# A change to a kernel

A Trainium2 kernel in raw Bass. Each change is traced through the code before it is run; then its result is given, and at the end why.

## The inputs

From the reference program:

~~~python
D_MODEL = 1024
BATCH = 1
SEQ = 256
DEPTH = 2
D_A = 512
CONV_WIDTH = 3
H_B = 4
DK_B = 128
DV_B = 128
D_BK = H_B * DK_B
D_BV = H_B * DV_B
HGRN_CHUNK = 16
G_C = 4
GC_CH = 128
D_C = G_C * GC_CH
SGU_CHUNK = 128
D_FF = 2816
N_EXPERTS = 8
TOP_K = 2
D_FF_EXPERT = 2816
N_DENSE = (DEPTH + 1) // 2
N_MOE = DEPTH // 2
N_IN = 3 * D_A + 2 * D_BK + 2 * D_BV + 2 * D_C + 3 * D_MODEL
EPS = 1e-6
LB_FLOOR = 1e-30
kernel_name = "hybrid_conv_hgrn2_gmlp_moe_adaln"
_drawn_inputs = setup_inputs
def setup_inputs(seed: int = 0) -> dict:
    key = jax.random.key(seed)
    ks = jax.random.split(key, 32)
    f32 = jnp.float32
    def nrm(k, shape, scale):
        return jax.random.normal(k, shape, f32) * scale
    return {
        "x": nrm(ks[0], (BATCH, SEQ, D_MODEL), 1.0),
        "c": nrm(ks[1], (BATCH, D_MODEL), 1.0),
        "ada_w": nrm(ks[2], (DEPTH, D_MODEL, 6 * D_MODEL), D_MODEL ** -0.5),
        "ada_b": nrm(ks[3], (DEPTH, 6 * D_MODEL), 0.02),
        "norm_mix_w": 1.0 + nrm(ks[4], (DEPTH, D_MODEL), 0.02),
        "norm_ffn_w": 1.0 + nrm(ks[5], (DEPTH, D_MODEL), 0.02),
        "w_in": nrm(ks[6], (DEPTH, D_MODEL, N_IN), D_MODEL ** -0.5),
        "conv_w": nrm(ks[7], (DEPTH, CONV_WIDTH, D_A), CONV_WIDTH ** -0.5),
        "hgrn_lb_logits": nrm(ks[8], (DEPTH, D_BK), 0.5),
        "hgrn_norm_w": 1.0 + nrm(ks[9], (DEPTH, D_BV), 0.02),
        "sgu_norm_w": 1.0 + nrm(ks[10], (DEPTH, D_C), 0.02),
        "sgu_w": nrm(ks[11], (DEPTH, G_C, SGU_CHUNK, SGU_CHUNK), SGU_CHUNK ** -0.5),
        "sgu_b": 1.0 + nrm(ks[12], (DEPTH, G_C, SGU_CHUNK), 0.1),
        "w_br_a": nrm(ks[13], (DEPTH, D_A, D_MODEL), D_A ** -0.5),
        "w_br_b": nrm(ks[14], (DEPTH, D_BV, D_MODEL), D_BV ** -0.5),
        "w_br_c": nrm(ks[15], (DEPTH, D_C, D_MODEL), D_C ** -0.5),
        "w_o": nrm(ks[16], (DEPTH, D_MODEL, D_MODEL), D_MODEL ** -0.5),
        "ffn_w1": nrm(ks[17], (N_DENSE, D_MODEL, D_FF), D_MODEL ** -0.5),
        "ffn_w3": nrm(ks[18], (N_DENSE, D_MODEL, D_FF), D_MODEL ** -0.5),
        "ffn_w2": nrm(ks[19], (N_DENSE, D_FF, D_MODEL), D_FF ** -0.5),
        "moe_router_w": nrm(ks[20], (N_MOE, D_MODEL, N_EXPERTS), D_MODEL ** -0.5),
        "moe_router_b": nrm(ks[21], (N_MOE, N_EXPERTS), 0.01),
        "moe_w1": nrm(ks[22], (N_MOE, N_EXPERTS, D_MODEL, D_FF_EXPERT), D_MODEL ** -0.5),
        "moe_w3": nrm(ks[23], (N_MOE, N_EXPERTS, D_MODEL, D_FF_EXPERT), D_MODEL ** -0.5),
        "moe_w2": nrm(ks[24], (N_MOE, N_EXPERTS, D_FF_EXPERT, D_MODEL), D_FF_EXPERT ** -0.5),
        "final_norm_w": 1.0 + nrm(ks[25], (D_MODEL,), 0.02),
    }
def setup_inputs(seed=0):
    import zlib
    import numpy as np
    out = dict(_drawn_inputs(seed))
    spreads = {}
    factors = {'hgrn_lb_logits': 3.821,
     'hgrn_norm_w': 14.009,
     'sgu_norm_w': 17.71,
     'moe_router_b': 33.455,
     'final_norm_w': 7.944,
     'norm_ffn_w': 3.29}
    for name, (base, spread) in spreads.items():
        noise = np.random.default_rng([zlib.crc32(name.encode()), seed]).standard_normal(out[name].shape)
        drawn = base * np.exp(spread * noise) if base else spread * noise
        out[name] = __import__('jax').numpy.asarray(drawn.astype(out[name].dtype))
    for name, factor in factors.items():
        out[name] = (out[name] * factor).astype(out[name].dtype)
    return out
~~~

## The kernel

This version passes the check below. Parts that the changes do not touch are left out, as marked.

~~~python
from contextlib import ExitStack
import concourse.bass as bass
from concourse import mybir
P = 128
F32 = mybir.dt.float32
F32R = mybir.dt.float32r
I32 = mybir.dt.int32
U32 = mybir.dt.uint32
U8 = mybir.dt.uint8
ALU = mybir.AluOpType
ACT = mybir.ActivationFunctionType
AX_X = mybir.AxisListType.X
T = 256
TT = T // P
D = 1024
KD = D // P
HB = 4
FF = 2816
NF = FF // P
NE = 8
# ... lines 21 to 23 left out
NLEV = 9
# ... lines 25 to 114 left out
EVENTS = event_plan()
UNIT_AT = {k: n for n, (k, _) in enumerate(UNITS)}
EVENT_AT = {k: n for n, (k, _) in enumerate(EVENTS)}
# ... lines 118 to 120 left out
    for key, _ in UNITS:
# ... lines 122 to 125 left out
        elif kind in ("i", "v", "ffn", "gatea", "gateb", "gatec", "ya", "yb", "yc"):
            used += (2 if kind[0] == "y" else 4) if key[-1] % 2 == 0 else 0
            signal[key] = ("used", used, used)
        elif kind in HEAD_GROUPS or kind == "wo":
# ... lines 130 to 201 left out
ZERO_AT = {SPLIT_POS[FILL_FROM + 2 * n]: b for n, b in enumerate(ZERO_BLOCKS)}
# ... lines 203 to 205 left out
def program(nc, x, c, ada_w, ada_b, norm_mix_w, norm_ffn_w, w_in, conv_w, lb_logits, hgrn_norm_w,
# ... lines 207 to 209 left out
    with ExitStack() as ctx:
        def sb(name, shape, dt=F32):
            return ctx.enter_context(nc.sbuf_tensor(name, shape, dt))
        def sem(name):
            return ctx.enter_context(nc.semaphore(name))
# ... lines 215 to 217 left out
        Y_BANKS = [psA[2 * ((EVENT_AT["gather0"] + 1) % 2) + j] for j in range(2)]
        raw = sb("raw", [P, RAW, PIECE])
        split = sb("split", [P, SPL, 2, PIECE], F32R)
        yS = sb("yS", [P, 2, HB, T], F32R)
        with ExitStack() as dense:
            hS = dense.enter_context(nc.sbuf_tensor("hS", [P, 2, KD, T], F32R))
            merged = dense.enter_context(nc.sbuf_tensor("merged", [P, KD, T], F32))
        hidE = sb("hidE", [P, 2, NF, CAP], F32R)
        sb("spare", [P, 3 * KD * T - 2 * NF * CAP])
        xE = yS[:, :, :, :].rearrange("p a b t -> p a (b t)").rearrange("p a (k s) -> p a k s", k=KD)
# ... lines 228 to 230 left out
        with ExitStack() as ffn:
            hid_hi = ffn.enter_context(nc.sbuf_tensor("hid_hi", [P, NF + 2, T], F32R))
            hid_16 = ffn.enter_context(nc.sbuf_tensor("hid_16", [P, 16, T], F32R))
# ... lines 234 to 239 stand in the diff
        mod = sb("mod", [P, DEPTH, 48])
        wm = sb("wm", [P, DEPTH, 2, KD])
        cact = sb("cact", [P, KD])
        lbs = sb("lbs", [P, DEPTH, 3, HB])
        ident = sb("ident", [P, P])
# ... lines 245 to 251 left out
        iotas = sb("iotas", [P, 2, P], I32)
# ... lines 253 to 261 left out
        rows = sb("rows", [P, 2, 4])
# ... lines 263 to 270 left out
        picked = sb("picked", [P, REX, NE * JEX])
        FB, KB, QB, GB, QT, KT, ITOK, AB, AC, AH = (work[:, j, :] for j in range(10))
        VTOK, UB, GS, YB, OSQ, OSD = AB, AC, KB, FB, KT, QT
        hid_lo = [hid_16[:, f, :] for f in range(16)] \
            + [yS[:, f // HB, f % HB, :] for f in range(NF - 16)]
        xrow = sig[:, :, :].rearrange("p a b -> p (a b)").rearrange("p (t d) -> p t d", t=TT)
        stackA = merged[:, 0, 0:P]
        stackB = merged[:, 1, 0:P]
        stackC = merged[:, 2, 0:P]
        wrow = AC.rearrange("p (l g s) -> p l g s", l=DEPTH, g=HB)
        def whole(n):
            return work[:, (0, 1, 2, 6)[n], :]
        htok = work[:, 0:2, :]
        oacc = work[:, 4:6, :]
        ye = work[:, 6, :]
        scf = sc[:, :, :, :].rearrange("p a b c -> p (a b c)")
        gwT = scf[:, 0:T]
        sel = scf[:, 2 * T:2 * T + 4 * CAP].rearrange("p (a t s) -> p a t s", a=2, t=TT)
        ada1 = work[:, 9, :]
        scale_acc = work[:, 3, :]
        norm_acc = {s: merged[:, 4 * n:4 * n + 4, :].rearrange("p a b -> p (a b)") for n, s in enumerate(NORM_SUMS[:2])}
        factor = work[:, 3, 0:T].rearrange("p (t m) -> p t m", t=TT)
        g2bc = work[:, 7, :]
        g2col = work[:, 8, :]
        fwbc = adacc[:, :]
        xrow1 = work[:, 9, :]
        yg = work[:, 0:4, :]
# ... lines 298 to 302 left out
        s_fw = sem("finalw_loaded")
        s_out = sem("out_stored")
# ... lines 305 to 311 stand in the diff
        s_mpc = sem("mod_piece_used")
        s_whole = [sem(f"whole_piece_{n}_loaded") for n in range(4)]
# ... lines 314 to 324 left out
        s_ev = sem("event_ready")
# ... lines 326 to 333 left out
        s_h = sem("h_low_ready")
# ... lines 335 to 337 left out
        s_qk = sem("level_operands_ready")
# ... lines 339 to 343 left out
        s_yl = sem("branch_input_low")
        s_mh = sem("merged_high")
        s_ml = sem("merged_low")
        s_mg = sem("merged_ready")
        s_mt = sem("merged_rows_turned")
        s_sel = sem("selection_ready")
        s_gw = sem("g2_columns_ready")
        s_fr = sem("final_reciprocal")
        s_items = sem("items_ready")
        s_prob = sem("top2_prob_ready")
# ... lines 354 to 377 left out
        s_sct = sem("scatter_results")
        s_add = sem("scatter_added")
# ... lines 380 to 385 stand in the diff
        stacks = [
            (stackA[ADA_B:ADA_B + 96, :], ada_b.rearrange("l (r p) -> (l r) p", p=P)),
# ... lines 388 to 394 left out
        more_small = [
            (wrow.rearrange("p l g s -> p (l g) s"), sgu_w.rearrange("l g t s -> t (l g) s")),
            (sgub[:, :, :, :].rearrange("p l g t -> p (l g t)"),
             sgu_b.rearrange("(a l) g t -> a (l g t)", a=1).to_broadcast([P, DEPTH * HB * P])),
            (rtw[:, :, :], router_w[0].rearrange("(k p) e -> p k e", p=P)),
            (rtb[:, :], router_b.to_broadcast([P, NE])),
        ]
        @block.sync
        def _(sp):
# ... lines 404 to 417 left out
            for pos, (_, name, l, row, col, cols) in enumerate(PIECES):
# ... lines 419 to 431 left out
                if pos == MORE_AT:
                    for dst, more in more_small:
                        sp.dma_start(dst, more).then_inc(s_more, 16)
                if pos in ZERO_AT:
                    sp.wait_ge(s_sc, 2)
                    table, row = ZERO_AT[pos]
                    sp.dma_start({"x": xrows, "y": yrows}[table][row:row + P, :], scf[:, 0:D]).then_inc(s_fill, 16)
# ... lines 439 to 492 left out
        def _(pool):
            step = 0
            def link(ins):
                nonlocal step
                step += 1
                ins.then_inc(s_pool, 1)
                pool.wait_ge(s_pool, step)
            pool.memset(ones[:, :], 1.0).then_inc(s_const, 1)
            link(pool.memset(ident[:, :], 0.0))
            pool.affine_select(out=ident[:, :], in_=ident[:, :], compare_op=ALU.not_equal, fill=1.0, base=0,
                               pattern=[[-1, P]], channel_multiplier=1).then_inc(s_const, 1)
            pool.iota(iotas[:, 0, :], pattern=[[0, P]], base=0, channel_multiplier=1).then_inc(s_const, 1)
            pool.iota(iotas[:, 1, :], pattern=[[1, P]], base=0, channel_multiplier=0).then_inc(s_const, 1)
            link(pool.memset(tri[:, :], 1.0))
            pool.affine_select(out=tri[:, :], in_=tri[:, :], compare_op=ALU.is_ge, fill=0.0, base=0,
# ... lines 508 to 513 left out
                      allow_small_or_imprecise_dtypes=True).then_inc(s_const, 1)
            pool.iota(ov[:, 1, :], pattern=[[CAP, JEX], [0, NE]], base=CAP, channel_multiplier=0,
                      allow_small_or_imprecise_dtypes=True).then_inc(s_const, 1)
# ... lines 517 to 524 stand in the diff
            pool.wait_ge(s_ev, EVENT_AT[("ada", 9)] + 1)
            pool.dma_start(fwbc, final_norm_w.rearrange("(a d) -> a d", a=1).to_broadcast([P, D])).then_inc(s_fw, 16)
            pool.wait_ge(s_idx, 1)
# ... lines 528 to 552 left out
        def _(pe):
# ... lines 554 to 570 left out
            def mm(o, a, b, start, stop):
                return pe.matmul(o, a, b, start=start, stop=stop, skip_group_check=True)
# ... lines 573 to 578 left out
            def tile(o, w, k, cols, first, end, x=None):
                for wp, hp in PASSES:
                    last = mm(o, w[wp][:, cols:cols + P], (x or hS)[:, hp, k, :], first and (wp, hp) == PASSES[0],
                              end and (wp, hp) == PASSES[-1])
                return last
            def project(key, chunk=None):
                for j in range(2):
                    bank = open_unit(key(j))
                    for q in range(2):
                        w = next_split()
                        order = [(m, kk) for m in range(2) for kk in range(4)]
                        if chunk and j == 0:
                            order = [(m, kk) for kk in range(4) for m in range(2)]
                        for m, kk in order:
                            if chunk and j == 0 and m == 0:
                                chunk(4 * q + kk)
                            last = tile(bank[:, m * T:(m + 1) * T], w, 4 * q + kk, kk * 256 + m * P,
# ... lines 596 to 609 stand in the diff
                    if q % 2:
                        yield q // 2
            def half_rows(banks, nq, x):
                for q in range(nq):
                    w = next_split()
                    for tt in range(TT):
                        for kk in range(2):
                            for wp, hp in ((0, 0), (1, 0), (0, 1)):
                                last = mm(banks[tt][:, :], x[:, hp, 2 * q + kk, tt * P:(tt + 1) * P],
                                          w[wp][:, kk * 512:(kk + 1) * 512], (q, kk, wp, hp) == (0, 0, 0, 0),
                                          (q, kk, hp) == (nq - 1, 1, 1))
                    last.then_inc(s_used, 1)
            def turn_merged(l, i, bank):
# ... lines 623 to 625 left out
                for m in range(2):
                    col = (2 * i + m) % 4 * P
                    for tt in range(TT):
                        row = merged[:, 4 * (i // 2) + 2 * tt:4 * (i // 2) + 2 * tt + 2, :].rearrange("p a b -> p (a b)")
                        last = pe.transpose(bank[:, m * T + tt * P:m * T + (tt + 1) * P], row[:, col:col + P], ident[:, :])
                last.then_inc(s_mt, 1)
            def stat_pair(bank, count, j):
# ... lines 633 to 636 left out
                if j == 3:
                    last.then_inc(s_ev, 1)
# ... lines 639 to 642 left out
            def ada_sum(s, bank=None, ks=range(KD)):
# ... lines 644 to 649 left out
                if ks[-1] == KD - 1:
                    last.then_inc(s_unit if s in NORM_SUMS else s_ev, 1)
# ... lines 652 to 665 left out
            def half_section(s, h):
# ... lines 667 to 674 left out
                last.then_inc(s_half if s else s_ev, 1)
# ... lines 676 to 678 left out
            def row_factors(bank):
# ... lines 680 to 682 left out
                last.then_inc(s_ev, 1)
            def start_units():
# ... lines 685 to 701 left out
                pe.wait_ge(s_eD, emptied(EVENTS, EVENT_AT["half", 0], "D"))
                fill(psA[2 * (EVENT_AT["half", 0] % 2)], FILL_LOWER)
                for n, key in enumerate(keys):
                    w = next_split()
                    for m in range(2):
                        for kk in range(4):
                            if n == 0 and m == 0:
                                pe.wait_ge(s_h, kk + 1)
                            last = tile(banks[n][:, m * T:(m + 1) * T], w, 4 + kk, kk * 256 + m * P, False, kk == 3)
                    last.then_inc(s_used, 1)
            def level(l, j):
                if j == 0:
                    pe.wait_ge(s_uD, emptied(UNITS, UNIT_AT[(l, "q", 1)], "D"))
# ... lines 715 to 726 stand in the diff
                banks = open_event((l, "sgu"))
                for g in range(HB):
                    for tt in range(TT):
                        col = (g % 2) * T + tt * P
                        last = mm(banks[g // 2][:, col:col + P], VTOK[:, tt * 512 + g * P:tt * 512 + (g + 1) * P],
                                  wT[:, l, g, :], True, True)
                last.then_inc(s_ev, 1)
            def attend(l):
                pe.wait_ge(s_eD, emptied(EVENTS, EVENT_AT[(l, "lev", NLEV - 1)], "D"))
                pe.wait_ge(s_uA, emptied(UNITS, UNIT_AT[(l, "i", 1)], "A"))
                banks = open_event((l, "o"))
                for h in range(HB):
                    v0, v1 = (ITOK[:, tt * 512 + h * P:tt * 512 + (h + 1) * P] for tt in range(TT))
                    col = (h % 2) * T
# ... lines 741 to 747 stand in the diff
                banks = open_event((l, "ostat"))
                for j in range(2):
                    last = mm(banks[j][:, :], ones[:, :], OSQ[:, j * 512:(j + 1) * 512], True, True)
                last.then_inc(s_ev, 1)
            def mixer(l):
                if l == 0:
# ... lines 754 to 764 left out
                    pe.wait_ge(s_h, KD)
                def chunk(k):
                    pe.wait_ge(s_h, 2 * KD * l + k + 1)
                lev = 0
                if l == 0:
                    turn_gating()
                for g in HEAD_GROUPS:
# ... lines 772 to 778 stand in the diff
                            level(l, lev)
                            lev += 1
                        if (g, j) == ("u", 0):
# ... lines 782 to 785 left out
                for n, b in enumerate(BRANCHES):
                    for hh in range(2):
                        half_rows([open_unit((l, "gate" + b, 2 * hh + tt)) for tt in range(TT)], 4, hS)
# ... lines 789 to 821 left out
            def dense_ffn():
                for pair in range(NF // 2):
                    banks = [open_unit(("ffn", 2 * pair + m)) for m in range(2)]
                    for which in range(2):
                        for q in range(2):
# ... lines 827 to 832 left out
                            for m, kk in order:
                                k = 4 * q + kk
                                if pair == 0 and which == 0 and m == 0:
                                    pe.wait_ge(s_h, KD + k + 1)
# ... lines 837 to 860 left out
                for j in range(4):
                    if j == 3:
                        stat, _ = open_event((1, "norm1"))
                    for f, w in zip(range(BANKWISE, NF), ws):
                        if j == 3:
                            down(f, w, (6,))
                            last = down(f, w, (7,))
                            last.then_inc(s_used if f < NF - 1 else s_ev, 1)
                        else:
                            last = down(f, w, (2 * j, 2 * j + 1))
                    if j < 3:
                        last.then_inc(s_dn if j % 2 == 0 else s_ev, 1)
# ... lines 873 to 888 left out
            pe.transpose(open_unit("c")[:, 0:KD], stackC[0:KD, :], ident[0:KD, 0:KD]).then_inc(s_unit, 1)
# ... lines 890 to 902 left out
            pe.transpose(bank[:, NA_ROWS:NA_ROWS + NB_ROWS], stackB[0:NB_ROWS, :],
                         ident[0:NB_ROWS, 0:NB_ROWS]).then_inc(s_unit, 1)
# ... lines 905 to 934 left out
            mm(bank[:, 2 * NE:3 * NE], ones[:, :], route[:, 0, NE:2 * NE], False, True).then_inc(s_unit, 1)
# ... lines 936 to 969 left out
            with pe.Fori(0, n_items) as i:
# ... lines 971 to 985 left out
                def tokens(xs, k):
# ... lines 987 to 1038 left out
        def _(act):
            step = [0]
            def link(ins):
                step[0] += 1
                ins.then_inc(s_a, 1)
                act.wait_ge(s_a, step[0])
            split_now = [0]
            def high_parts(upto):
                for n in range(split_now[0], min(upto, NSPLIT)):
# ... lines 1048 to 1051 left out
                    copy(split[:, n % SPL, 0, :], raw[:, pos % RAW, :]).then_inc(s_hi, 1)
# ... lines 1053 to 1064 left out
            def event(key):
                n = EVENT_AT[key]
                act.wait_ge(s_ev, n + 1)
                return psA[2 * (n % 2)], psA[2 * (n % 2) + 1]
            def copy(o, i):
                return act.activation(o, i, ACT.Copy)
            act.dma_start(stackC[0:KD, :], c.rearrange("b (r p) -> (b r) p", p=P)).then_inc(s_c, 16)
            for dst, src in stacks:
                act.dma_start(dst, src).then_inc(s_small, 16)
# ... lines 1074 to 1076 left out
            for j in range(4):
                copy(xT[:, 2 * j:2 * j + 2, :].rearrange("p a b -> p (a b)"), unit(("x", j))[:, :]).then_inc(s_uA, 1)
            copy(vecs[:, :], unit(("vec", 0))[:, 0:NA_ROWS + NB_ROWS]).then_inc(s_uA, 1)
# ... lines 1080 to 1086 left out
            def start_norm():
                std(vst[:, 2:4], vst[:, 0:2], D).then_inc(s_rms, 1)
                bank, _ = event((0, "norm1"))
                copy(rstd[:, :], bank[:, 0:T]).then_inc(s_eA, 1)
                for h in range(2):
                    high_parts(h)
                    act.wait_ge(s_eD, emptied(EVENTS, EVENT_AT["half", h], "D"))
                    for k in range(4 * h, 4 * h + 4):
                        act.wait_ge(s_xr, k + 1)
                        ins = act.activation(hS[:, 0, k, :] if h else merged[:, k, :], merged[:, k, :], ACT.Identity,
                                             bias=mod[:, 0, k:k + 1])
                        if k % 2:
                            ins.then_inc(s_hh if h else s_hf, 2 if h else 1)
# ... lines 1100 to 1104 left out
            def norm(l, second):
# ... lines 1106 to 1109 left out
                for j in range(4):
# ... lines 1111 to 1115 left out
                    elif l:
                        act.wait_ge(s_eD, emptied(EVENTS, EVENT_AT[f"down{j // 2}"], "D"))
# ... lines 1118 to 1122 left out
                for k in range(KD):
# ... lines 1124 to 1126 left out
                    dst = merged[:, k, :] if experts else hS[:, 0, k, :]
                    ins = act.activation(dst, merged[:, k, :], ACT.Identity, bias=mod[:, l, sh:sh + 1])
                    ins.then_inc(s_hh, 1)
            def half(buf, j):
                return buf[:, j * 512:(j + 1) * 512]
            def branch_high(l, n):
                act.wait_ge(s_y, 3 * l + n + 1)
                src = {"a": AH, "c": UB, "b": YB}[BRANCHES[n]]
                copy(yS[:, 0, :, :].rearrange("p a b -> p (a b)"), src).then_inc(s_yh, 1)
            def mixer(l):
# ... lines 1137 to 1140 left out
                for g in HEAD_GROUPS:
                    for j in range(2):
# ... lines 1143 to 1145 left out
                        if g == "f":
                            act.activation(half(FB, j), bank[:, :], ACT.Sigmoid)
                            act.activation(half(KB, j), bank[:, :], ACT.Sigmoid, scale=-1.0).then_inc(s_uA, 1)
                        elif g in ("q", "g"):
                            act.activation(sig[:, j, :], bank[:, :], ACT.Sigmoid).then_inc(s_sig, 1)
                        elif g == "v":
                            link(act.activation(sig[:, 2 + j, :], bank[:, :], ACT.Square, accum_out=vst[:, j:j + 1]))
                            std(vst[:, 2 + j:3 + j], vst[:, j:j + 1], 512).then_inc(s_vst, 1)
                        else:
                            if g == "u" and j == 0:
                                act.wait_ge(s_y, 3 * l + 1)
                            copy(half({"ab": AB, "ac": AC, "i": ITOK, "u": UB}[g], j), bank[:, :]).then_inc(s_uA, 1)
                        if (g, j) == ("u", 1):
                            branch_high(l, 0)
                        if (g, j) == ("g", 0):
                            banks = event((l, "ostat"))
                            std(half(OSD, 0), banks[0][:, :], P)
                            std(half(OSD, 1), banks[1][:, :], P).then_inc(s_eA, 1)
                        if (g, j) == ("u", 0):
                            banks = event((l, "o"))
                            act.activation(half(OSQ, 0), banks[0][:, :], ACT.Square)
                            act.activation(half(OSQ, 1), banks[1][:, :], ACT.Square).then_inc(s_osq, 1)
                spares = [psA[2 * (EVENT_AT[e] % 2) + 1] for e in (("ada", 6 * l + 4), (l, "norm2"))]
                def merged_high(i):
                    act.wait_ge(s_mt, 4 * l + i + 1)
                    copy(hS[:, 0, 2 * i:2 * i + 2, :].rearrange("p a b -> p (a b)"), spares[i % 2][:, :]).then_inc(s_mh, 1)
# ... lines 1172 to 1193 left out
            def ffn_high(f):
                act.wait_ge(s_uD, emptied(UNITS, UNIT_AT[("ffn", f)], "D"))
                copy(hid_hi[:, f, :], sig[:, f % 4, T:2 * T]).then_inc(s_fhi, 1)
# ... lines 1197 to 1204 left out
            def item_high(i, n):
# ... lines 1206 to 1210 left out
                copy(split[:, (NSPLIT + n) % SPL, 0, :], raw[:, pos % RAW, :]).then_inc(s_hi, 1)
            def rows_out(key, dst, j):
                copy(dst[:, j // 2, (j % 2) * 512:(j % 2 + 1) * 512], unit((key, j))[:, :]).then_inc(s_uA, 1)
# ... lines 1214 to 1219 left out
            for j in range(2):
                copy(g2bc[:, j * 512:(j + 1) * 512], unit(("g2", j))[:, :]).then_inc(s_uA, 1)
            item_high(0, 1)
            def tokens(bank, j):
                copy(xE[:, 0, 4 * j:4 * j + 4, :].rearrange("p a b -> p (a b)"), bank[:, 0:4 * CAP]).then_inc(s_xhi, 1)
# ... lines 1225 to 1266 left out
            copy(gwT[0:CAP, :], psU[0][0:CAP, 0:T]).then_inc(s_gate, 1)
            for tt in range(TT):
                act.wait_ge(s_add, 2 * tt + 2)
                act.activation(work[:, 8 + tt, :], oacc[:, tt, :], ACT.Square, accum_out=vst[:, tt:tt + 1]).then_inc(s_a, 1)
# ... lines 1271 to 1274 left out
        def _(dve):
            step = [0]
            def link(ins):
                step[0] += 1
                ins.then_inc(s_v, 1)
            def settle():
                dve.wait_ge(s_v, step[0])
            split_now = [0]
            def low_parts(upto):
                for n in range(split_now[0], min(upto, NSPLIT)):
                    dve.wait_ge(s_hi, n + 1)
                    TTN(split[:, n % SPL, 1, :], raw[:, SPLIT_POS[n] % RAW, :],
                        split[:, n % SPL, 0, :].bitcast(F32), ALU.subtract).then_inc(s_lo, 1)
# ... lines 1288 to 1301 left out
            def event(key):
                n = EVENT_AT[key]
                dve.wait_ge(s_ev, n + 1)
                return psA[2 * (n % 2)], psA[2 * (n % 2) + 1]
# ... lines 1306 to 1327 stand in the diff
            TTN(cact[:, :], cact[:, :], unit("c")[:, 0:KD], ALU.mult).then_inc(s_uD, 1)
            link(dve.memset(lbs[:, 0, 1, :], 1.0))
# ... lines 1330 to 1339 left out
            def product(s, k):
# ... lines 1341 to 1351 left out
                else:
                    dve.wait_ge(s_afree, n)
                    STT(acc, raw[:, pos % RAW, :], cact[:, k:k + 1], acc, ALU.mult, ALU.add).then_inc(s_afree, 1)
            def modulate(s):
                l, part = s // 6, s % 6
# ... lines 1357 to 1360 left out
                dst = mod[:, l, 8 * part:8 * part + 8]
                TTN(dst, bank[:, 0:KD], vecs[:, ADA_B + 8 * s:ADA_B + 8 * s + 8],
                    ALU.add).then_inc(s_uD if unit_sum else s_eD, 1)
                if part in (1, 4):
# ... lines 1365 to 1367 left out
                    else:
                        dve.wait_ge(s_eD, emptied(EVENTS, EVENT_AT[("ada", s)], "D"))
                    w = BV + (NFFN if second else NMIX) + KD * l
                    STT(wm[:, l, second, :], dst, 1.0, vecs[:, w:w + KD], ALU.add, ALU.mult).then_inc(s_mod, 1)
# ... lines 1372 to 1379 left out
            def norm(l, second):
# ... lines 1381 to 1385 left out
                dve.wait_ge(s_eA, emptied(EVENTS, EVENT_AT[(l, "norm2" if second else "norm1")], "A"))
# ... lines 1387 to 1398 left out
            def start_products(ns):
                for n in ns:
# ... lines 1401 to 1404 left out
                    for kk in range(2):
# ... lines 1406 to 1411 left out
                        else:
                            settle()
                            STT(acc, src, by, acc, ALU.mult, ALU.add).then_inc(s_afree, 1)
            def modulate_half(s, h):
# ... lines 1416 to 1420 left out
                dst = mod[:, 0, 8 * s + 4 * h:8 * s + 4 * h + 4]
                sums = bank[:, 0:4 * WIDE].rearrange("p (m r) -> p m r", r=WIDE)[:, :, 0]
                TTN(dst, sums, vecs[:, ADA_B + 8 * s + 4 * h:ADA_B + 8 * s + 4 * h + 4], ALU.add).then_inc(s_v if s else s_eD, 1)
                if s:
# ... lines 1425 to 1427 left out
                    STT(wm[:, 0, 0, 4 * h:4 * h + 4], dst, 1.0, vecs[:, w:w + 4], ALU.add, ALU.mult).then_inc(s_mod, 1)
# ... lines 1429 to 1433 left out
            def start_norm():
                start_products(range(2))
                dve.wait_ge(s_uA, 5)
                TTN(lbs[:, 1, 1, :], vecs[:, LB_ROW + HB:LB_ROW + 2 * HB], vecs[:, LB_ROW:LB_ROW + HB],
                    ALU.subtract).then_inc(s_lbsig, 1)
# ... lines 1439 to 1447 left out
                dve.wait_ge(s_eA, emptied(EVENTS, EVENT_AT[(0, "norm1")], "A"))
# ... lines 1449 to 1460 left out
                for k in (0, 2):
                    dve.wait_ge(s_hh, k + 2)
                    TTN(hS[:, 1, k:k + 2, :].rearrange("p a b -> p (a b)"), merged[:, k:k + 2, :].rearrange("p a b -> p (a b)"),
                        hS[:, 0, k:k + 2, :].rearrange("p a b -> p (a b)").bitcast(F32), ALU.subtract).then_inc(s_h, 2)
            def norm_low(l, second, k):
# ... lines 1466 to 1468 left out
                STT(hS[:, 1, k, :], merged[:, k, :], mod[:, l, sh:sh + 1], hS[:, 0, k, :].bitcast(F32),
                    ALU.add, ALU.subtract).then_inc(s_h, 1)
            def half(buf, j):
                return buf[:, j * 512:(j + 1) * 512]
            def prepare(l, j):
                h = 2 ** (j - 1)
                F, G, q, k, qt, kt = (b.rearrange("p (n c h) -> p n c h", c=2, h=h) for b in (FB, GB, QB, KB, QT, KT))
# ... lines 1476 to 1490 stand in the diff
                else:
                    link(TTN(G[:, :, 0, :], G[:, :, 0, :], F[:, :, 1, h - 1:h].to_broadcast([P, n, h]), ALU.mult))
                settle()
                dve.wait_ge(s_qk, l * (NLEV - 1) + j)
                link(TTN(F[:, :, 1, :], F[:, :, 1, :], F[:, :, 0, h - 1:h].to_broadcast([P, n, h]), ALU.mult))
            def keep_scores(l, j):
# ... lines 1497 to 1502 left out
                else:
                    dve.wait_ge(s_eD, emptied(EVENTS, EVENT_AT[(l, "lev", j - 1)], "D"))
# ... lines 1505 to 1513 stand in the diff
                dve.wait_ge(s_sig, SIG0[l] + {"q": 0, "g": 2}[g] + j + 1)
                TTN(half(dst, j), sig[:, j, :], bank[:, :], ALU.mult).then_inc(s_uD, 1)
            SIG0 = [0, 4 + NF]
            def turn_gating():
                for l in range(DEPTH):
                    bank = unit(("wt", l))
                    for g in range(HB):
                        ins = TTN(wT[:, l, g, :], bank[:, g * P:(g + 1) * P], tri[:, :], ALU.mult)
                    ins.then_inc(s_uD, 1)
            def mixer(l):
# ... lines 1524 to 1534 left out
                link(dve.memset(GB, 1.0))
                for h in range(HB):
                    if h % 2 == 0:
                        lows_beside((l, "f", h // 2))
                    dve.wait_ge(s_uA, emptied(UNITS, UNIT_AT[(l, "f", h // 2)], "A"))
                    o = slice(h * T, (h + 1) * T)
                    link(TS(FB[:, o], FB[:, o], lbs[:, l, 1, h:h + 1], lbs[:, l, 2, h:h + 1], ALU.mult, ALU.add))
                    link(TS(KB[:, o], KB[:, o], lbs[:, l, 1, h:h + 1], None, ALU.mult))
                for j in range(2):
                    gated(l, "q", j, QB)
                unit_done((l, "q", 1))
                prepare(l, 1)
                if l == 0:
                    turn_gating()
# ... lines 1549 to 1551 left out
                for j in range(3):
                    lows_beside((l, ("ab", "ab", "ac")[j], j % 2))
# ... lines 1554 to 1591 left out
                dve.wait_ge(s_qk, (l + 1) * (NLEV - 1))
                lows_beside((l, "u", 0))
                banks = event((l, "sgu"))
                for g in range(HB):
                    w = BV + SNW + HB * l + g
                    ins = STT(YB[:, g * T:(g + 1) * T].rearrange("p (n t) -> p n t", n=TT),
# ... lines 1598 to 1601 left out
                ins.then_inc(s_eD, 1)
                dve.wait_ge(s_eD, emptied(EVENTS, EVENT_AT[(l, "sgu")], "D"))
# ... lines 1604 to 1610 left out
                def branch_low(n):
                    dve.wait_ge(s_yh, 3 * l + n + 1)
                    src = {"a": AH, "c": UB, "b": YB}[BRANCHES[n]]
                    TTN(yS[:, 1, :, :].rearrange("p a b -> p (a b)"), src,
                        yS[:, 0, :, :].rearrange("p a b -> p (a b)").bitcast(F32), ALU.subtract).then_inc(s_yl, 1)
# ... lines 1616 to 1623 left out
                dve.wait_ge(s_eA, emptied(EVENTS, EVENT_AT[(l, "ostat")], "A"))
# ... lines 1625 to 1635 left out
                dve.wait_ge(s_eD, emptied(EVENTS, EVENT_AT[(l, "o")], "D"))
                unit_done((l, "g", 1))
                for h in range(HB):
                    w = BV + HNW + HB * l + h
                    o = slice(h * T, (h + 1) * T)
                    ins = STT(YB[:, o], YB[:, o], vecs[:, w:w + 1], GS[:, o], ALU.mult, ALU.mult)
                ins.then_inc(s_y, 1)
                def merged_low(j):
                    dve.wait_ge(s_mh, 4 * l + j + 1)
                    TTN(hS[:, 1, 2 * j:2 * j + 2, :].rearrange("p a b -> p (a b)"), spares[j % 2][:, :],
                        hS[:, 0, 2 * j:2 * j + 2, :].rearrange("p a b -> p (a b)").bitcast(F32), ALU.subtract).then_inc(s_ml, 1)
# ... lines 1647 to 1677 left out
                dve.wait_ge(s_eD, emptied(EVENTS, EVENT_AT[("ada", 6 * l + 2)], "D"))
                for j in range(4):
                    bank = unit((l, "wo", j))
                    for m in range(2):
                        ch = 2 * j + m
                        ins = STT(xT[:, ch, :], bank[:, m * T:(m + 1) * T], mod[:, l, 16 + ch:17 + ch], xT[:, ch, :],
                                  ALU.mult, ALU.add)
                        if m:
                            ins.then_inc(s_uD, 1)
# ... lines 1687 to 1694 left out
            def ffn_low(f):
                dve.wait_ge(s_fhi, f + 1)
                TTN(hid_lo[f], sig[:, f % 4, T:2 * T], hid_hi[:, f, :].bitcast(F32), ALU.subtract).then_inc(s_flo, 1)
# ... lines 1698 to 1718 left out
            dve.wait_ge(s_eD, emptied(EVENTS, EVENT_AT[("ada", 5)], "D"))
            low_parts(FFN_END + NF + SPL - LAST_ROWS)
            for e in range(2):
                for m in range(4):
# ... lines 1723 to 1728 left out
                    ins = STT(xT[:, ch, :], banks[m // 2][:, (m % 2) * T:(m % 2 + 1) * T],
                              mod[:, 0, 40 + ch:41 + ch], xT[:, ch, :], ALU.mult, ALU.add)
                    if m == 3:
                        ins.then_inc(s_eD, 1)
                    elif m == 1:
                        ins.then_inc(s_dx, 1)
# ... lines 1735 to 1740 left out
            dve.wait_ge(s_eD, emptied(EVENTS, EVENT_AT["down1"], "D"))
            mixer(1)
            def item_low(i, n):
                dve.wait_ge(s_hi, i * NPC + (NSPLIT + n + 1))
                slot = (NSPLIT + n) % SPL
                TTN(split[:, slot, 1, :], raw[:, (RAW0 + n) % RAW, :], split[:, slot, 0, :].bitcast(F32),
                    ALU.subtract).then_inc(s_lo, 1)
            for ch in range(KD):
                ins = TS(g2col[:, ch * P:(ch + 1) * P], ones[:, :], mod[:, 1, 40 + ch:41 + ch], None, ALU.mult)
            ins.then_inc(s_gw, 1)
# ... lines 1751 to 1756 left out
            SEL, LG, ONE, TWO, GATE, POS, IDX, TMP, CNT = 0, 1, 2, 3, 4, 5, 6, 7, 11
            bank = unit("logits")
            TTN(pair(LG), bank[:, 0:16 * NE].rearrange("p (t r) -> p t r", t=TT)[:, :, 0:NE],
                rtb[:, :].rearrange("p (a e) -> p a e", a=1).to_broadcast([P, TT, NE]), ALU.add).then_inc(s_uD, 1)
# ... lines 1761 to 1781 left out
            for tt in range(TT):
                if tt == 0:
                    dve.wait_ge(s_yst, 16)
                ins = TS(sel[:, 0, tt, :], slots[:, :], route[:, POS, tt * NE:tt * NE + 1], None, ALU.is_equal)
# ... lines 1786 to 1794 left out
            while shift < NO:
                dst = 0 if src else 1
# ... lines 1797 to 1953 left out
~~~

## The check

Each version is built for the chip and then run in the instruction-level simulator with its race detector on. The run must end, and the outputs must be finite and agree with the reference within bounds. A version can fail by a data race, a semaphore race, a deadlock, NaN or inf, wrong values, a read of memory that it has not written, or a refusal by the build. The simulator fills memory that was never written with NaN and refuses most reads of bytes that still belong to an earlier tile.

## Change 1, to the kernel above

~~~diff
--- before.py
+++ after.py
@@ -234,6 +234,7 @@
         work = sb("work", [P, 10, 1024])
         sc = sb("sc", [P, 3, HB, P])
         masks = sb("masks", [P, NLEV - 1, P], U8)
+        masks_back = sb("masks_back", [P, NLEV - 1, P], U8)
         wT = sb("wT", [P, DEPTH, HB, P])
         sgub = sb("sgub", [P, DEPTH, HB, P])
         vecs = sb("vecs", [P, NA_ROWS + NB_ROWS])
@@ -305,7 +306,6 @@
         s_fhi = sem("ffn_tile_high")
         s_flo = sem("ffn_tile_low")
         s_sqsum = sem("squares_summed")
-        s_cleared = sem("level_operands_cleared")
         s_dn = sem("down_first_bank_of_pair_ready")
         s_dx = sem("down_first_bank_of_pair_added")
         s_afree = sem("ada_products")
@@ -380,6 +380,8 @@
         s_gate = sem("last_gates_turned")
         s_ye = sem("expert_rows_ready")
         s_yfirst = sem("expert_first_half_ready")
+        def backward(buf, h):
+            return buf.rearrange("p (a t) -> p a t", t=T)[:, h, :][:, T - 1:P - 1:-1]
         def accumulator(s):
             return scale_acc if s % 6 == 4 else norm_acc.get(s, adacc[:, :])
         block = ctx.enter_context(nc.Block())
@@ -517,8 +519,6 @@
             pool.memset(sc[:, :, :, :], 0.0).then_inc(s_sc, 1)
             pool.wait_ge(s_ev, EVENT_AT[(0, "o")] + 1)
             pool.memset(sc[:, :, :, :], 0.0).then_inc(s_sc, 1)
-            pool.wait_ge(s_ev, EVENT_AT["down1"] + 1)
-            pool.memset(work[:, 4:6, :], 0.0).then_inc(s_cleared, 1)
             pool.wait_ge(s_fill, 16 * len(ZERO_BLOCKS))
             pool.dma_start(yrows[YROWS - 1:YROWS, :], scf[0:1, 0:D]).then_inc(s_yst, 16)
             pool.memset(stored[:, :], 0.0).then_inc(s_ye, 1)
@@ -596,14 +596,17 @@
                                         q == 0 and m == 0 and kk == 0, q == 1 and kk == 3)
                         last.then_inc(s_used, 1)
                     yield j
-            def project_rows(key):
+            def project_rows(key, back):
                 banks = [open_unit(key(tt)) for tt in range(TT)]
                 for q in range(4):
                     w = next_split()
                     for tt in range(TT):
                         for kk in range(2):
                             for wp, hp in ((0, 0), (1, 0), (0, 1)):
-                                last = mm(banks[tt][:, :], hS[:, hp, 2 * q + kk, tt * P:(tt + 1) * P],
+                                tokens = hS[:, hp, 2 * q + kk, tt * P:(tt + 1) * P]
+                                if tt and back:
+                                    tokens = hS[:, hp, 2 * q + kk, T - 1:P - 1:-1]
+                                last = mm(banks[tt][:, :], tokens,
                                           w[wp][:, kk * 512:(kk + 1) * 512], (q, kk, wp, hp) == (0, 0, 0, 0),
                                           (q, kk, hp) == (3, 1, 1))
                     last.then_inc(s_used, 1)
@@ -715,12 +718,15 @@
                 else:
                     pe.wait_ge(s_qk, l * (NLEV - 1) + j)
                 banks = open_event((l, "lev", j))
-                ks, qs = (KB, QB) if j == 0 else (KT, QT)
-                for tt in range(TT if j < NLEV - 1 else 1):
-                    for h in range(HB):
-                        s0 = h * T + tt * P
-                        t0 = s0 if j < NLEV - 1 else h * T + P
-                        last = mm(banks[tt][:, h * P:(h + 1) * P], ks[:, s0:s0 + P], qs[:, t0:t0 + P], True, True)
+                for h in range(HB):
+                    o = slice(h * P, (h + 1) * P)
+                    if j == 0:
+                        mm(banks[0][:, o], KB[:, h * T:h * T + P], QB[:, h * T:h * T + P], True, True)
+                        last = mm(banks[1][:, o], backward(KB, h), backward(QB, h), True, True)
+                    elif j < NLEV - 1:
+                        last = mm(banks[0][:, o], KT[:, o], QT[:, o], True, True)
+                    else:
+                        last = mm(banks[0][:, o], KT[:, h * T:h * T + P], QT[:, h * T + P:(h + 1) * T], True, True)
                 last.then_inc(s_ev, 1)
             def sgu_mix(l):
                 pe.wait_ge(s_uD, emptied(UNITS, UNIT_AT[(l, "v", 1)], "D"))
@@ -741,7 +747,7 @@
                     o = banks[h // 2]
                     mm(o[:, col:col + P], v0, sc[:, 0, h, :], True, True)
                     mm(o[:, col + P:col + T], v0, sc[:, 2, h, :], True, False)
-                    last = mm(o[:, col + P:col + T], v1, sc[:, 1, h, :], False, True)
+                    last = mm(o[:, col + P:col + T], v1, sc[:, 1, h, ::-1], False, True)
                 last.then_inc(s_ev, 1)
             def head_stat(l):
                 pe.wait_ge(s_osq, l + 1)
@@ -772,7 +778,7 @@
                     if l == 0 and g in START_GROUPS:
                         continue
                     rows = g in ("i", "v")
-                    run = project_rows(lambda j: (l, g, j)) if rows else \
+                    run = project_rows(lambda j: (l, g, j), g == "i") if rows else \
                         project(lambda j: (l, g, j), chunk if g == "f" else None)
                     for j in run:
                         if lev < NLEV and (g, j) not in NO_LEVEL:
@@ -1306,22 +1312,22 @@
             TTN, TS, STT = dve.tensor_tensor, dve.tensor_scalar, dve.scalar_tensor_tensor
             BV = NA_ROWS
             link(dve.memset(eps[:, :], EPS))
-            link(dve.memset(work[:, 4:6, :], 0.0))
             link(dve.memset(items[:, :], 0.0))
             dve.wait_ge(s_const, 9)
             xor = work[:, 0, 0:P].bitcast(I32)
-            above = work[:, 1, 0:P]
+            above, below = work[:, 1, 0:P], work[:, 1, P:2 * P]
             link(TTN(xor, iotas[:, 0, :], iotas[:, 1, :], ALU.bitwise_xor))
             link(TTN(above, iotas[:, 1, :], iotas[:, 0, :], ALU.is_gt))
+            link(TTN(below, iotas[:, 0, :], iotas[:, 1, :], ALU.is_gt))
             settle()
             for j in range(8):
                 link(STT(work[:, 2, j * P:(j + 1) * P], xor, float(2 ** j), above, ALU.is_ge, ALU.mult))
+                link(STT(work[:, 3, j * P:(j + 1) * P], xor, float(2 ** j), below, ALU.is_ge, ALU.mult))
             link(dve.tensor_copy(masks[:, 0, :], ident[:, :]))
             settle()
-            for j in range(1, 8):
-                a = work[:, 2, (j - 1) * P:j * P]
-                ins = TTN(masks[:, j, :], a, work[:, 2, j * P:(j + 1) * P], ALU.subtract)
-                if j < 7:
+            for row, dst in ((2, masks), (3, masks_back)):
+                ins = TTN(dst[:, 1:8, :].rearrange("p j t -> p (j t)"), work[:, row, 0:7 * P], work[:, row, P:8 * P], ALU.subtract)
+                if row == 2:
                     link(ins)
             ins.then_inc(s_rows, 1)
             dve.wait_ge(s_cact, 1)
@@ -1476,15 +1482,25 @@
                 if j > 1:
                     dve.wait_ge(s_ev, EVENT_AT[(l, "lev", j - 1)] + 1)
                 settle()
-                if l and j == 1:
-                    dve.wait_ge(s_cleared, 1)
-                if j == 1:
-                    link(dve.tensor_copy(kt[:, :, 0, :], k[:, :, 0, :]))
-                else:
+                if j == NLEV - 1:
                     link(TTN(kt[:, :, 0, :], k[:, :, 0, :], G[:, :, 0, :], ALU.mult))
-                TTN(qt[:, :, 1, :], q[:, :, 1, :], F[:, :, 1, :], ALU.mult).then_inc(s_qk, 1)
-                if j == NLEV - 1:
+                    TTN(qt[:, :, 1, :], q[:, :, 1, :], F[:, :, 1, :], ALU.mult).then_inc(s_qk, 1)
                     return
+                f4, g4, q4, k4 = (b.rearrange("p (a t n c h) -> p a t n c h", a=HB, t=TT, c=2, h=h) for b in (FB, GB, QB, KB))
+                for tt in range(TT):
+                    kp, qp = (b[:, 0:HB * P].rearrange("p (a t) -> p a t", a=HB) for b in (KT, QT))
+                    if tt:
+                        kp, qp = kp[:, :, ::-1], qp[:, :, ::-1]
+                    kp, qp = (b.rearrange("p a (n c h) -> p a n c h", c=2, h=h) for b in (kp, qp))
+                    if j == 1:
+                        link(dve.tensor_copy(kp[:, :, :, 0, :], k4[:, :, tt, :, 0, :]))
+                    else:
+                        link(TTN(kp[:, :, :, 0, :], k4[:, :, tt, :, 0, :], g4[:, :, tt, :, 0, :], ALU.mult))
+                    ins = TTN(qp[:, :, :, 1, :], q4[:, :, tt, :, 1, :], f4[:, :, tt, :, 1, :], ALU.mult)
+                    if tt:
+                        ins.then_inc(s_qk, 1)
+                    else:
+                        link(ins)
                 n = 1024 // (2 * h)
                 if j == 1:
                     link(dve.tensor_copy(G[:, :, 0, :], F[:, :, 1, :]))
@@ -1505,9 +1521,10 @@
                 if j == NLEV - 1:
                     ins = dve.tensor_copy(sc[:, 2, :, :].rearrange("p h t -> p (h t)"), banks[0][:, :])
                 else:
-                    m = masks[:, j:j + 1, :].to_broadcast([P, HB, P])
                     for tt in range(TT):
-                        ins = dve.copy_predicated(sc[:, tt, :, :], m, banks[tt][:, :].rearrange("p (h t) -> p h t", h=HB))
+                        m = (masks_back if tt and j else masks)[:, j:j + 1, :].to_broadcast([P, HB, P])
+                        ins = dve.copy_predicated(sc[:, tt, :, :], m,
+                                                  banks[tt if j == 0 else 0][:, :].rearrange("p (h t) -> p h t", h=HB))
                 ins.then_inc(s_eD, 1)
             def gated(l, g, j, dst):
                 bank = unit((l, g, j))
~~~

### Trace

1. The hunks, in order.
 - New SBUF tensor `masks_back` [P, 8, P] U8: 1024 bytes per partition.
 - `s_cleared` is dropped.
 - `backward(buf, h)` gives columns 255 down to 128 of head h.
 - Pool loses `wait_ge(s_ev, down1)` and the memset of `work[:, 4:6]` (QT, KT).
 - `project_rows(key, back)`: for tt=1 the stationary tokens of `hS` are reversed.
 - `level`: level 0 writes banks 0 and 1 with bank 1 reversed; levels 1 to 7 write bank 0 only, from `KT[:, o]`, `QT[:, o]`; level 8 keeps its halves.
 - `attend`: `sc[:, 1, h, ::-1]`.
 - The caller passes `g == "i"`.
 - DVE start: no memset of QT/KT; `below` added; row 3 of `work` used; masks made by two wide subtractions.
 - `prepare`: packed writes of KT/QT columns 0:512.
 - `keep_scores`: mask and bank choice per tt.

2. `masks_back` adds 1 KiB. `RAW`, `SPL` and other shapes are left out, so no total can be formed.

3. Does removing the DVE memset leave KT or QT unwritten? Take j=1, h=1. For tt=0, `kp[:, :, :, 0, :]` is columns 0, 2, ..., 126 of each 128-column head block. For tt=1 the view is reversed first, so index 0 maps to column 127, index 2 to 125: all odd columns. QT gets odd columns from tt=0 and even columns from tt=1. At j=4 (h=8), tt=0 writes KT columns 0-7, 16-23, ..., and tt=1 writes 127-120, 111-104, ..., down to 15-8. At j=7 (h=64), KT receives 0-63 then 127-64. Every one of the 512 columns is rewritten at each level, so the PE read `KT[:, o]`, with `o` up to 512, meets no old bytes.

4. Level 8 has h=128 and n=4. `kt[:, :, 0, :]` covers columns 256a to 256a+127; `qt[:, :, 1, :]` covers 256a+128 to 256a+255. PE reads exactly `KT[:, h*T:h*T+P]` and `QT[:, h*T+P:(h+1)*T]`. These old-format writes are complete for that read. The packed leftovers from level 7 are overwritten where read.

5. Are the shapes consistent? `f4` splits 1024 as a=4, t=2, n=64/h, c=2, h. With tt and c indexed, the operand is [P, 4, 64/h, h]. `kp` after the split of 128 into n, 2, h has the same shape. Steps for the reversed side are negative, and stay within 512 columns. Three free dimensions remain, which fits the three-pattern 3-D layout if the partition is the separate channel count; the Trainium skill (SBUF — State Buffer) describes an operand as start address plus step/count pairs with one `num_active_channels`. All partitions are unchanged.

6. Does the packed product hold the right scores? Bank 0 at [s, t] is the sum over d of KT[d, s] times QT[d, t]. For s in a c=0 half and t in the c=1 half of the same block, it is the tt=0 score with t above s, selected by `above`. For tt=1, key s sits at 127-s, in a c=1 half, and query t at 127-t in the c=0 half. Then s' exceeds t', which `below` selects. Since 127-x equals x xor 127, the xor of the pair is unchanged, so the same level band applies. Cross terms between the two chunks fall at places such as KT c=0 (tt=0) with QT c=0 (tt=1), which have the same c within the block, so neither band at this level selects them.

7. Masks: `work[:, 2, j*P:]` holds xor >= 2^j and above, for j 0 to 7. The wide subtraction of `0:7P` minus `P:8P` writes `masks[:, 1:8]`, slice 1 being band [1, 2), slice 7 band [64, 128). That equals the old loop. `masks_back[:, 0]` is never written; is it read? `masks_back if tt and j` excludes j=0, which closes this.

8. Order around the masks: both row-2 and row-3 STTs are linked, with `settle()` before the subtractions. The row-2 subtraction is linked and row 3 takes `s_rows`, still one increment in total. `masks_back` is first read at `keep_scores(0, 1)`, earlier in the kernel than slice 7 of `masks` was needed. DVE carries no printed wait on `s_rows`; the waiters are left out. A long stretch of DVE instructions with waits on other engines lies between. Row 3 is also `scale_acc` and `factor`; their first writers come later, and `whole(n)` uses rows 0, 1, 2 and 6, not 3. No printed access conflicts.

9. Level 0: `banks[1]` is `backward(KB)` against `backward(QB)`, both taking columns 255 to 128. The identity mask keeps the diagonal, so slot p of `sc[:, 1]` is token 127-p. That agrees with the layout of step 6.

10. `attend`: partition p of `sc[:, 1]` is token 255-p. `v1` comes from ITOK tt=1, whose rows must match. `project_rows(..., g == "i")` uses `hS[..., T-1:P-1:-1]` as stationary columns, so output partition p is token 255-p. The contraction pairs correctly, and `::-1` on the moving columns restores query order for `o[:, col+P:col+T]`. `v0` with `sc[:, 2]` has neither side reversed: level 8 uses forward columns. Group "v" passes False, so `sgu_mix` is unchanged. Layer 0 skips START_GROUPS; `start_units` writes with the `tile` layout `banks[n][:, m*T:...]`, not row form, so "i" is not among what it printed.

11. Are reversed matmul operands legal? The stationary and moving reads stay in one partition row, with 128 columns. The Trainium skill (TensorE: Matmul & The Clock Gate) gives negative column steps down to -1023 inside the fast-weight-load range, so a step of -1 is encodable. Nothing printed rejects it.

12. Semaphores: `s_qk` gets one increment per level, on tt=1's `qp` or on level 8's `qt`. So `wait_ge(s_qk, l*8+j)` still means the whole level; earlier tt=0 writes are linked and on the same in-order queue. `s_eD` still takes one increment per kept level. PE's one `s_ev` remains.

13. Overwrite hazards: `prepare(j)` waits for event lev j-1 before writing KT and QT, and level 0 does not read them. After the tt loop, G is rewritten one instruction after its reader, as the old pair of TTNs was followed too; DVE is FIFO, and the following F write is behind `settle()` and the `s_qk` wait.

14. Removal of `s_cleared`: did it order KT/QT across layers? PE's read of OSQ (KT) ends at event "ostat"; ACT waits for it before writing OSD (QT), and DVE waits `s_eA` for ostat in layer 0. DVE then also waits `s_eD` of "down1" before `mixer(1)`. Layer 1's writes therefore follow these uses. `oacc` reuses the rows after layer 1 has filled them, so it never depended on zeros.

15. Pool's next instruction, the DMA from `scf[0:1, 0:D]`, now starts as soon as `s_fill` is full. Pool's second memset of `sc` precedes it, and SP's fills that complete `s_fill` began only after `s_sc` reached 2, so the source is landed zeros. The DMA used to be issued after `s_cleared`, hence its order before layer 1's `sc` writes never came from that semaphore; the lines in `keep_scores` that may wait are left out. Issuing it earlier does not lengthen its overlap.

16. Weighing: the packing, masks, token order and counts agree. The riskiest new access is PE's read of all 512 packed KT/QT columns without any clear, closed by the tt=1 `kp`/`qp` writes through `[:, :, ::-1]`. Remaining doubt lies in the space total, the first `masks_back` read, and builder treatment of negative steps. The forecast is a pass.

Verdict before the run: it passes the check (chance of passing: 81 in 100).

### Result

The version was refused by the build.

~~~text
AssertionError: matmul: the stationary operand (lhsT) lowers to [[10240, 128], [-1, 128]], whose free dimension has a negative step; the compiler back end reads the stationary operand back to front, so lhsT cannot be reversed (the compiler back end: "RHS AP cannot have negative stride")
  line 911, in _: mixer(0)
  line 785, in mixer: level(l, lev)
  line 725, in level: last = mm(banks[1][:, o], backward(KB, h), backward(QB, h), True, True)
  line 572, in mm: return pe.matmul(o, a, b, start=start, stop=stop, skip_group_check=True)
~~~

## Trying a fix

The build refuses a negative free step in a stationary operand. Level 0's `mm(banks[1][:, o], backward(KB, h), backward(QB, h), True, True)` passes reversed KB as lhsT; [10240, 128] is its partition pair and [-1, 128] its 128 backward columns. The change introduced this with `backward`. The same slip stands in `project_rows`, where the reversed `hS` tokens are also stationary. The reversed QB and `sc` operands are moving and can stay. Packed scores need keys at 127-s, so reversed rows must remain: both stationary operands need forward-read copies. KB's copy fits KT columns 512 to 1023, which levels 1 to 7 no longer use. The 2x8x128 token copy fits `xE`, the view of `yS`, before branch inputs need it. PE must wait for the token copy.

~~~diff
--- before.py
+++ after.py
@@ -381,4 +381,5 @@
         s_ye = sem("expert_rows_ready")
         s_yfirst = sem("expert_first_half_ready")
+        s_back = sem("backward_tokens_ready")
         def backward(buf, h):
             return buf.rearrange("p (a t) -> p a t", t=T)[:, h, :][:, T - 1:P - 1:-1]
@@ -599,4 +600,6 @@
             def project_rows(key, back):
                 banks = [open_unit(key(tt)) for tt in range(TT)]
+                if back:
+                    pe.wait_ge(s_back, key(0)[0] + 1)
                 for q in range(4):
                     w = next_split()
@@ -606,5 +609,5 @@
                                 tokens = hS[:, hp, 2 * q + kk, tt * P:(tt + 1) * P]
                                 if tt and back:
-                                    tokens = hS[:, hp, 2 * q + kk, T - 1:P - 1:-1]
+                                    tokens = xE[:, hp, 2 * q + kk, :]
                                 last = mm(banks[tt][:, :], tokens,
                                           w[wp][:, kk * 512:(kk + 1) * 512], (q, kk, wp, hp) == (0, 0, 0, 0),
@@ -723,5 +726,5 @@
                     if j == 0:
                         mm(banks[0][:, o], KB[:, h * T:h * T + P], QB[:, h * T:h * T + P], True, True)
-                        last = mm(banks[1][:, o], backward(KB, h), backward(QB, h), True, True)
+                        last = mm(banks[1][:, o], KT[:, (HB + h) * P:(HB + h + 1) * P], backward(QB, h), True, True)
                     elif j < NLEV - 1:
                         last = mm(banks[0][:, o], KT[:, o], QT[:, o], True, True)
@@ -1558,4 +1561,10 @@
                     link(TS(FB[:, o], FB[:, o], lbs[:, l, 1, h:h + 1], lbs[:, l, 2, h:h + 1], ALU.mult, ALU.add))
                     link(TS(KB[:, o], KB[:, o], lbs[:, l, 1, h:h + 1], None, ALU.mult))
+                settle()
+                link(dve.tensor_copy(KT[:, HB * P:2 * HB * P].rearrange("p (a t) -> p a t", a=HB)[:, :, ::-1],
+                                     KB.rearrange("p (a t) -> p a t", t=T)[:, :, P:T]))
+                dve.wait_ge(s_h, 2 * KD * l + KD)
+                link(dve.tensor_copy(xE[:, 0, :, ::-1], hS[:, 0, :, :].bitcast(F32)[:, :, P:T]))
+                dve.tensor_copy(xE[:, 1, :, ::-1], hS[:, 1, :, :].bitcast(F32)[:, :, P:T]).then_inc(s_back, 1)
                 for j in range(2):
                     gated(l, "q", j, QB)
~~~

Both stationary operands now read forward, while DVE reverses on its writes. The KB copy precedes the q increments that level 0 waits for; `s_back` rises once per layer before PE reads `xE`. No SBUF is added, and the semaphore replaces `s_cleared`. Risks are a left-out use of `yS` at that point, the left-out group order, and a second fault in the masks or reversed DVE and moving patterns. These leave a pass more likely than not. Chance of passing: 75 in 100.

The patched version failed with a data race.

~~~text
RaceCondition: Single-core race (core 0)
WRITE(work) without proper synchronization with prior op READ(work) which is DVE instruction #127, but this WRITE is only synchronized with DVE instructions through #121.
Prior Instruction I-9903 : DVE TensorTensor wait:S[dve_step]>=62 out=[dt.float32@work_set+5120:[[10240, 128], [4, 128], [1, 2]]] in=[dt.float32@work_set+1024:[[10240, 128], [256, 4], [4, 32], [1, 2]], dt.float32@work_set+3072:[[10240, 128], [256, 4], [4, 32], [1, 2]]] op=AluOpType.mult  update:S[dve_step]++1
Current Instruction I-9907 : DVE TensorTensor out=[dt.float32@work_set+3072:[[10240, 128], [4, 256], [1, 2]]] in=[dt.float32@work_set+3072:[[10240, 128], [4, 256], [1, 2]], dt.float32@work_set+3:[[10240, 128], [4, 256], [0, 2]]] op=AluOpType.mult  update:S[dve_step]++1
~~~

### A second try, on top of the first

The first fault is gone: the build and levels 0 and 1 get past, and a second fault it hid now shows. The prior op, DVE #127, is `prepare`'s tt=0 `kp` product at j=2: it reads GB at work offset 3072 and writes KT at 5120. I-9907, four numbers later, is `link(TTN(G[:, :, 0, :], ...))`, which rewrites GB. Its synchronization reaches only #121. Between them stand tt=0 `qp`, tt=1 `kp` and tt=1 `qp`. The change split one whole-row product with the rewrite's own pattern into two chunk products, without a wait. Program order does not satisfy the detector here. Both `kp` products are linked, so `settle()` in this else branch covers every GB reader. At j=1 nothing reads G in the loop, and the F rewrite already has `settle()` and the `s_qk` wait.

~~~diff
--- before.py
+++ after.py
@@ -1509,4 +1509,5 @@
                     link(dve.tensor_copy(G[:, :, 0, :], F[:, :, 1, :]))
                 else:
+                    settle()
                     link(TTN(G[:, :, 0, :], G[:, :, 0, :], F[:, :, 1, h - 1:h].to_broadcast([P, n, h]), ALU.mult))
                 settle()
~~~

At every level from 2 to 7 both GB reads are now complete before GB is rewritten. The wait counts only `s_v` increments already issued ahead of it on DVE, so it cannot deadlock. Level 8 returns earlier. The run stopped at level 2, so the reversed order in `attend`, the `xE` copy's second layer and the final values remain untested; their recount shows no conflict. Chance of passing: 78 in 100.

The patched version passed the check.

The pass confirms that the two forward copies satisfy the build and that `settle()` orders the GB reads before the rewrite. It also shows reversed moving operands accepted. No run tested `s_back` or the `s_h` wait alone; the patched version was not run on a chip. That `yS` is free when copied rests on left-out lines. The G rewrite on DVE now waits for both `kp` products and the tt=0 `qp` product. The two patches together cure both faults.

## Why change 1 failed

The rule comes from the message: lhsT may not step backwards in its free dimension. `mm(o, a, b, ...)` passes `a` as lhsT, so the side of the product decides. Before the change, `ks[:, s0:s0 + P]` and the `hS` tokens ran forward.

The second rule is the detector's: between compute instructions on DVE, queue order does not by itself order a write after an earlier read. Before the change, one product read `G[:, :, 0, :]` with the access pattern of the rewrite that followed, and that version passed without a wait. What let it pass was likely that shared pattern, with which the rewrite itself also reads G before it overwrites it. The per-chunk `g4` reads no longer match it, so a wait or an explicit drain has to cover them, here the wait on `s_v`.

On a chip. The build refuses this version, so no program exists and nothing reaches a chip.

The trace in hindsight. Step 11 went wrong. It asked the right question and closed it with "so a step of -1 is encodable. Nothing printed rejects it." It treated lhsT and rhs alike, and took the range on the skill page TensorE: Matmul & The Clock Gate as permission. That line gives the condition for fast weight load; it does not say that the builder accepts a reversed stationary operand.

Step 10 even called the reversed `hS` "stationary columns" without testing that role. The reversed `sc[:, 1, h, ::-1]` and `backward(QB, h)` are moving; both stand in the patched version, which passed.

Step 13 was the second slip. It said that G is rewritten "one instruction after its reader, as the old pair of TTNs was followed too; DVE is FIFO". Queue order alone does not show that the earlier reader is complete when the rewrite is issued. The old reader shared the rewrite's pattern and the new ones do not, and the tt=0 reader is I-9903 against the rewrite's I-9907, with three instructions between them. The first run after the build accepted the kernel stopped there.

To carry over. When a change reverses a matmul operand with a negative slice, find out first whether it is the stationary or the moving one: this build refuses a negative free-dimension step on the lhsT of a matmul like these, so as long as the operand stays lhsT that reversal has to be in the stored data before the matmul reads it, here by a copy, while reversed moving operands passed. When one operation is split into several with new access patterns, check again each same-engine rewrite that follows without a wait.
